# A change to a kernel

A Trainium2 kernel in Tile. Each change is traced through the code before it is run; then its result is given, and at the end why.

## The inputs

From the reference program:

~~~python
D_MODEL = 1024
BATCH = 1
SEQ = 1024
DEPTH = 1
PLE_DIM = 256
N_HEADS = 8
N_KV = 2
HPG = N_HEADS // N_KV
HEAD_DIM = 64
ROT_DIM = HEAD_DIM // 4
ROPE_THETA = 500000.0
CMP_BLOCK = 32
CMP_STRIDE = 16
CMP_HIDDEN = 128
SEL_BLOCK = 64
SEL_TOPK = 16
WINDOW = 512
Q_BLOCK = 128
CONV_CH = 512
CONV_WIDTH = 31
FFN_DIM = 2816
FFN_CONV_WIDTH = 3
EPS = 1e-6
NEG = -1e30
FORCED_SCORE = 1e6
ATT_W = N_HEADS * HEAD_DIM
KV_W = N_KV * HEAD_DIM
IN_COLS = ATT_W + 6 * KV_W + 3 * N_HEADS + 2 * CONV_CH + 2 * D_MODEL
kernel_name = "hybrid_nsa_conformer_convffn_block"
_first_inputs = setup_inputs
_narrow_inputs = setup_inputs
~~~

The reference program's inputs, by name, type and shape:

~~~text
x: float32 [1, 1024, 1024]
p: float32 [1, 1, 1024, 256]
positions: int32 [1, 1024]
norm_mix_g: float32 [1, 1024]
w_in: float32 [1, 1024, 4376]
pe_k: float32 [1, 32, 64]
pe_v: float32 [1, 32, 64]
cmp_k_w1: float32 [1, 2048, 128]
cmp_k_w2: float32 [1, 128, 64]
cmp_v_w1: float32 [1, 2048, 128]
cmp_v_w2: float32 [1, 128, 64]
conv_dw_w: float32 [1, 31, 1, 512]
conv_dw_b: float32 [1, 512]
conv_ln_g: float32 [1, 512]
conv_ln_b: float32 [1, 512]
w_a: float32 [1, 512, 1024]
w_b: float32 [1, 512, 1024]
w_o: float32 [1, 1024, 1024]
norm_ffn_g: float32 [1, 1024]
w_up: float32 [1, 1024, 5632]
ffn_dw_w: float32 [1, 3, 1, 5632]
ffn_dw_b: float32 [1, 5632]
w_down: float32 [1, 2816, 1024]
norm_ple_g: float32 [1, 1024]
w_ple_gate: float32 [1, 1024, 1024]
w_ple_proj: float32 [1, 256, 1024]
norm_final_g: float32 [1024]
~~~

## The kernel

This version passes the check below. Parts that the changes do not touch are left out, as marked.

~~~python
from contextlib import ExitStack
import numpy as np
import concourse.bass as bass
import concourse.tile as tile
from concourse import mybir
from concourse._compat import with_exitstack
F32 = mybir.dt.float32
F32R = mybir.dt.float32r
BF16 = mybir.dt.bfloat16
I32 = mybir.dt.int32
AF = mybir.ActivationFunctionType
OP = mybir.AluOpType
AX = mybir.AxisListType
P = 128
T = 1024
D = 1024
KD = D // P
NCH = T // P
FFN = 2816
# ... lines 20 to 45 left out
def block_kernel(ctx, tc, xT, pT, pos, par_d, w_in, ck1, ck2, cv1, cv2, w_a, w_b, w_o, w_up, w_down,
                 w_pg, w_pp, outT):
    nc = tc.nc
    sb = ctx.enter_context(tc.tile_pool(name="sb", bufs=1))
    dr = ctx.enter_context(tc.tile_pool(name="dr", bufs=1, space=bass.MemoryType.DRAM))
    BUFS = {"sums": 3, "nm": 4, "rr": 3, "H": 4, "M": 4}
    count = [0]
    pools, where = {}, {}
    def open_pool(name, side=None, **bufs):
        pool = tc.tile_pool(name=name, bufs=1, side=side, reuse_waits="tile")
        pools[name] = pool, pool.__enter__(), bufs
        where.update({tag: pools[name][1] for tag in bufs})
        BUFS.update(bufs)
    def close_pool(*names):
        for name in names:
            pool, tiles, bufs = pools.pop(name)
            pool.__exit__(None, None, None)
            for tag in [tag for tag in bufs if where[tag] is tiles]:
                del where[tag]
# ... lines 65 to 74 stand in the diff
        if psum[0] is not None:
            psum[0].__exit__(None, None, None)
        psum[0] = tc.tile_pool(name="ps", bufs=1, space=bass.MemoryType.PSUM, reuse_waits="tile")
        psum[1] = psum[0].__enter__()
        PB.clear()
        PB.update(banks)
    def ps(tag, shape):
        count[0] += 1
        return psum[1].tile(shape, F32, name=f"ps{tag}_{count[0]}", tag="ps" + tag, bufs=PB[tag])
    conv_ps = tc.tile_pool(name="conv_ps", bufs=1, space=bass.MemoryType.PSUM, reuse_waits="tile")
    conv_banks = conv_ps.__enter__()
    psum_banks(A=2, PT=1, F=1)
    def f(ap):
        return ap.bitcast(F32)
    HALF = [slice(0, 512), slice(512, 1024)]
    def split_w(raw, shape, hi_tag="wh", lo_tag="wl", eng=nc.gpsimd):
        hi = t(hi_tag, shape, F32R)
        lo = t(lo_tag, shape, F32R)
        nc.scalar.activation(hi, raw, AF.Copy)
        eng.tensor_tensor(lo, raw, f(hi), op=OP.subtract)
        return hi, lo
    def load_w(src, shape, hi_tag="wh", lo_tag="wl", raw_tag="raw", eng=nc.gpsimd):
        raw = t(raw_tag, shape)
        nc.sync.dma_start(raw, src)
        return split_w(raw, shape, hi_tag, lo_tag, eng)
# ... lines 100 to 103 left out
    def product(pz, w, xh, xl, o=0):
        n = len(xh)
        for k in range(n):
            hi, lo = w[0][:, k, o:o + P], w[1][:, k, o:o + P]
            for s in HALF:
                nc.tensor.matmul(pz[:, s], hi, xh[k][:, s], start=k == 0, stop=False)
                nc.tensor.matmul(pz[:, s], hi, xl[k][:, s], start=False, stop=False)
            for s in HALF:
                nc.tensor.matmul(pz[:, s], lo, xh[k][:, s], start=False, stop=k == n - 1)
    def wcols(w, c0, n, k0=0, k1=KD):
        return w[k0 * P:k1 * P, c0:c0 + n].rearrange("(k p) c -> p k c", p=P)
    par = sb.tile([P, N_PAR], F32, name="par")
    nc.sync.dma_start(par, par_d)
    ident = sb.tile([P, P], F32, name="ident")
    nc.gpsimd.memset(ident, 0.0)
    nc.gpsimd.affine_select(out=ident, in_=ident, pattern=[[-1, P]], compare_op=OP.not_equal, fill=1.0,
# ... lines 120 to 126 stand in the diff
    nc.vector.memset(mhalf, -0.5)
    def rstd_part(sqs, c0, n, tag0="F", tag="PT"):
        cs, s = slice(c0, c0 + n), slice(c0 * P, (c0 + n) * P)
        pt = ps(tag0, [P, n])
        for c in range(n):
            for i, sq in enumerate(sqs):
                nc.tensor.matmul(pt[:, c:c + 1], sq[:, c * P:(c + 1) * P], ones, start=i == 0,
                                 stop=i + 1 == len(sqs))
        first = nc.vector.tensor_scalar(rT[:, cs], pt, 1.0 / D, EPS, op0=OP.mult, op1=OP.add)
        mark = nc.gpsimd.tensor_tensor(rT[:, cs], rT[:, cs], mhalf[:, cs], op=OP.pow)
        pr = ps(tag, [P, n * P])
        for c in range(n):
            nc.tensor.matmul(pr[:, c * P:(c + 1) * P], rT[:, c0 + c:c0 + c + 1].to_broadcast([P, P]), ident,
                             start=True, stop=True)
        return [first, mark, nc.scalar.activation(Rs[:, s], pr, AF.Copy)]
    def rstd(sq, *tags):
        return rstd_part([sq[0]], 0, 4, *tags) + rstd_part([sq[1]], 4, 4, *tags)
    def queued_after(*marks):
        st = ExitStack()
        for m in marks:
            st.enter_context(tc.issue_after(m.ins))
        return st
    def split_gain(j, src, goff, uh, ul):
        g = par[:, goff + j:goff + j + 1]
        hi = nc.scalar.activation(uh, src, AF.Copy, scale=g)
        return hi, nc.vector.scalar_tensor_tensor(ul, src, g, f(uh), op0=OP.mult, op1=OP.subtract)
    def add_sq_half(j, src, sq, hf, eng):
        if j == 0:
            nc.scalar.activation(sq[hf], src[:, HALF[hf]], AF.Square)
        else:
            s = t("PW", [P, 512])
            nc.scalar.activation(s, src[:, HALF[hf]], AF.Square)
            eng.tensor_tensor(sq[hf], sq[hf], s, op=OP.add)
    def new_sq():
        return [t("PW", [P, 512]) for _ in range(2)]
    def add_sq(j, src, sq, *engs):
        for hf in range(2):
            add_sq_half(j, src, sq, hf, engs[hf % len(engs)])
    uh, ul = [], []
    for k in range(KD):
        uh.append(t("U1" if k < 4 else "U2", [P, T], F32R))
        ul.append(t("U1" if k < 4 else "U2", [P, T], F32R))
    sq = new_sq()
    xts, split_marks = [], []
    w_first = load_w(wcols(w_in, C_GLU, P), [P, KD, P])
    for k in range(KD):
        xt = t("H" if k < 4 else "M", [P, T])
        for s in HALF if k < 2 else [slice(0, T)]:
            nc.sync.dma_start(xt[:, s], xT[k * P:(k + 1) * P, s])
            marks = split_gain(k, xt[:, s], O_GMIX, uh[k][:, s], ul[k][:, s])
        xts.append(xt)
        split_marks.append(marks)
        if k == 5:
            w_second = load_w(wcols(w_in, C_GLU + 512, P), [P, KD, P])
# ... lines 181 to 185 left out
    rTh = sb.tile([P, NCH], F32, name="rTh")
    nc.vector.tensor_scalar(rTh, rT, 0.5, None, op0=OP.mult)
    scr = t("Q", [P, T])
    msk = sb.tile([P, 6, P], BF16, name="msk")
# ... lines 190 to 200 left out
    cmask = sb.tile([P, 120], BF16, name="cmask")
    nc.vector.tensor_copy(cmask, cms)
    valid = sb.tile([P, 1], F32, name="valid")
# ... lines 204 to 207 left out
    posi = sb.tile([P, NP], I32, name="posi")
# ... lines 209 to 212 left out
    posf = sb.tile([P, NP], F32, name="posf")
    nc.vector.tensor_copy(posf, posi)
    tg = t("PW", [P, 256])
# ... lines 216 to 218 left out
    cosT = sb.tile([P, NP, 8], F32, name="cosT")
    sinT = sb.tile([P, NP, 8], F32, name="sinT")
# ... lines 221 to 236 left out
    def rope(v, cos, sin, shape, e=nc.vector):
        n = int(np.prod(shape[1:]))
        tm = t("PW", [P, 4, 64])
# ... lines 240 to 248 left out
        lo = (slice(None),) * (len(shape) - 1) + (slice(0, 8),)
        hi = (slice(None),) * (len(shape) - 1) + (slice(8, 16),)
        x1, x2 = v[lo], v[hi]
        e.tensor_tensor(tm[0], x1, cos, op=OP.mult)
        e.tensor_tensor(tm[1], x2, sin, op=OP.mult)
        e.tensor_tensor(tm[2], x2, cos, op=OP.mult)
        e.tensor_tensor(tm[3], x1, sin, op=OP.mult)
        e.tensor_tensor(x1, tm[0], tm[1], op=OP.subtract)
        e.tensor_tensor(x2, tm[2], tm[3], op=OP.add)
    def z_tile(*w):
        pz = ps("A", [P, T])
# ... lines 260 to 262 left out
    def bg(n):
        for _ in range(min(n, len(pending))):
            pending.pop(0)()
# ... lines 266 to 269 left out
    def conv(j, y):
# ... lines 271 to 275 left out
        acc[j] = t("H", [P, T])
        nc.scalar.activation(acc[j], a, AF.Copy)
    cmp_w = {}
    def compress_w(name, w1, tag, ope, h8):
        if h8 == 0:
            cmp_w[name] = [], t("PW", [P, 640])
        ws, kt = cmp_w[name]
        raw = t("M", [P, 8, P])
        nc.sync.dma_start(raw, w1.rearrange("(j p) h -> p j h", p=P)[:, h8 * 8:(h8 + 1) * 8, :])
        ws.append(split_w(raw, [P, 8, P], tag, tag))
        pe = par[:, ope + h8 * 8:ope + h8 * 8 + 8]
        nc.gpsimd.tensor_tensor(raw, raw, pe[:, :, None].to_broadcast([P, 8, P]), op=OP.mult)
        nc.vector.tensor_reduce(kt[:, h8 * 128:(h8 + 1) * 128], raw.rearrange("p j h -> p h j"), AX.X, OP.add)
    W1 = (("k", ck1, "V", O_PEK), ("v", cv1, "K", O_PEV))
    def times_r(dst, pz, early):
        if early:
            nc.scalar.activation(dst, pz, AF.Copy)
            nc.vector.tensor_tensor(dst, dst, Rs, op=OP.mult)
        else:
            nc.vector.tensor_tensor(dst, pz, Rs, op=OP.mult)
    for j in range(4):
        wa = w_first if j == 0 else load_w(wcols(w_in, C_GLU + j * P, P), [P, KD, P])
        pa = z_tile(*wa)
        ya = t("Q", [P, T])
        times_r(ya, pa, j == 0)
        wb = load_w(wcols(w_in, C_GLU + 512 + j * P, P), [P, KD, P]) if j else w_second
        pb = z_tile(*wb)
        yb = t("Q", [P, T])
        times_r(yb, pb, j == 0)
        nc.scalar.activation(yb, yb, AF.Tanh, scale=0.5)
        y = t("PS", [P, T])
        nc.vector.scalar_tensor_tensor(y, yb, 1.0, ya, op0=OP.add, op1=OP.mult)
        conv_y.append(y)
# ... lines 309 to 312 left out
    def ln_half(hf):
        nt = [t("PS", [P, 2, CONV_CH]) for _ in range(2)]
        st = []
        def one(c):
            n = nt[c // 2][:, c % 2, :]
            pt = ps("PT", [P, CONV_CH])
# ... lines 319 to 330 left out
        def back(j):
            pt = ps("PT", [P, 512])
            for c in range(4):
                nc.tensor.transpose(pt[:, c * P:(c + 1) * P], nt[c // 2][:, c % 2, j * P:(j + 1) * P], ident)
            v = t("PW", [P, 512])
            nc.scalar.activation(v, pt, AF.Identity, scale=par[:, O_LG + j:O_LG + j + 1],
                                 bias=par[:, O_LB + j:O_LB + j + 1])
            th = t("PW", [P, 512])
            nc.scalar.activation(th, v, AF.Tanh, scale=0.5)
            nc.vector.scalar_tensor_tensor(v, th, 1.0, v, op0=OP.add, op1=OP.mult)
            nc.sync.dma_start(c_d[j * P:(j + 1) * P, hf * 512:(hf + 1) * 512], v)
        for c in range(4):
            pending.append(lambda c=c: one(c))
        for j in range(4):
            pending.append(lambda j=j: back(j))
    ln_half(0)
    ln_half(1)
    ga_d = dr.tile([D, T], F32, name="ga_d")
    gb_d = dr.tile([D, T], F32, name="gb_d")
    kcmp = sb.tile([P, 2, 64], F32R, name="kcmp")
    vcmp = sb.tile([64, 2, P], F32R, name="vcmp")
    def compress_in(col0):
        pz = z_tile(*load_w(wcols(w_in, col0, P), [P, KD, P]))
        zr = t("Q", [P, T])
        nc.vector.tensor_tensor(zr, pz, Rs, op=OP.mult)
        zv = zr.rearrange("p (m two) -> p two m", two=2)
        x32 = t("M", [P, 2, 512])
        for pr in range(2):
            for g in range(2):
                nc.scalar.activation(x32[pr * 64:(pr + 1) * 64, g, :], zv[g * 64:(g + 1) * 64, pr, :], AF.Copy)
        return x32
    def compress_hidden(x32, tag, wk, bank):
        xh, xl = split_w(x32, [P, 2, 512], tag, tag)
        ws, kt = wk
        pbias = ps("PT", [P, 1])
        phid = ps(bank, [P, N_CMP, 2])
        for j in range(16):
            hi, lo = ws[j // 8]
# ... lines 369 to 375 left out
    def compress(hidden, w2s):
        h1s, ss, w2ts, kvs, pos_ = [], [], [], [], []
        for (phid, pbias, kt), w2 in zip(hidden, w2s):
            h1s.append(kt[:, 128:254].rearrange("p (n g) -> p n g", g=2))
            ss.append(kt[:, 256:382].rearrange("p (n g) -> p n g", g=2))
            w2ts.append(kt[:, 384:448])
            kvs.append(kt[0:64, 512:640].rearrange("p (g d) -> p g d", d=64))
            nc.sync.dma_start(w2ts[-1], w2)
            nc.gpsimd.memset(kvs[-1], 0.0)
        for (phid, pbias, kt), h1, s in zip(hidden, h1s, ss):
# ... lines 386 to 389 left out
        for h1, s in zip(h1s, ss):
            nc.gpsimd.tensor_scalar(s, s, 0.044715, 1.0, op0=OP.mult, op1=OP.add)
            nc.gpsimd.tensor_tensor(s, s, h1, op=OP.mult)
        for h1, s in zip(h1s, ss):
# ... lines 394 to 396 left out
        for h1, w2t, kv in zip(h1s, w2ts, kvs):
            po = ps("PT", [64, 2, 64])
# ... lines 399 to 406 left out
        pk = ps("PT", [P, 2, 64])
        kd = t("PW", [64, 2, 2, 64])
# ... lines 409 to 416 left out
    for j in range(NGA):
        pz = z_tile(*load_w(wcols(w_in, C_GA + j * P, P), [P, KD, P]))
        g_t = t("M", [P, T])
        nc.vector.tensor_tensor(g_t, pz, Rs, op=OP.mult)
        nc.scalar.activation(g_t, g_t, AF.Tanh, scale=0.5)
# ... lines 422 to 427 left out
    psum_banks(PT=2, O=2, F=2)
    gates = sb.tile([P, NCH, 24], F32, name="gates")
    def token_cols(c0, n, tags, evac, nbg=0):
        hs = [load_w(wcols(w_in, c0, n, h * 4, h * 4 + 4), [P, 4, n], *tags) for h in range(2)]
        for c in range(NCH):
            pz = ps("F" if c % 2 else "O", [P, n])
            for k in range(KD):
                wh, wl = hs[k // 4]
                cs = slice(c * P, (c + 1) * P)
# ... lines 437 to 440 left out
    def kv_branch(br, c0, n, tags):
# ... lines 442 to 444 left out
        def evac(c, pz):
# ... lines 446 to 453 left out
            cs = slice(h4 * 4, h4 * 4 + 4)
# ... lines 455 to 464 left out
                pk = ps("PT", [P, 512])
# ... lines 466 to 475 left out
    for g in range(2):
# ... lines 477 to 482 left out
        token_cols(C_Q + g * 256, 256, (("wh", "wl"), ("Q", "PT"))[g], evac_q, 1)
    first_gate = load_w(wcols(w_in, C_GA + NGA * P, P), [P, KD, P])
# ... lines 485 to 488 left out
    psum_banks(S=2, PT=2, O=2, F=2)
    nc.vector.tensor_scalar(gates[:, 0, 0:8], gates[:, 0, 0:8], valid, None, op0=OP.mult)
    oT = [t("H", [P, T]) for _ in range(4)]
# ... lines 492 to 494 left out
    def later(n, fn):
        delayed.setdefault(clock[0] + n, []).append(fn)
    def tick():
        for fn in delayed.pop(clock[0], []):
# ... lines 499 to 501 left out
    def other_matmuls():
        tiles = [(C_GA, j, ga_d) for j in range(NGA, KD)] + [(C_GB, j, gb_d) for j in range(KD)]
        nxt = first_gate
        crs = []
        def c_load():
            j = len(crs)
            cr = t("M" if j % 2 else "raw", [P, T])
            nc.sync.dma_start(cr, c_d[j * P:(j + 1) * P, :])
            crs.append(cr)
        ch, cl = [], []
        def c_split():
            j = len(ch)
            hi, lo = t("U1", [P, T], F32R), t("U1", [P, T], F32R)
            ch.append(hi)
            cl.append(lo)
# ... lines 517 to 522 left out
        for n, (_, j, dst) in enumerate(tiles):
            w = nxt
            for hf in range(2):
                if hf == 0 and n + 1 < len(tiles):
                    jn = tiles[n + 1][0] + tiles[n + 1][1] * P
                    nxt = load_w(wcols(w_in, jn, P), [P, KD, P])
                elif hf == 0:
                    c_load()
                    nxt = load_w(wcols(w_b, 0, 256, 0, 4), [P, 4, 256])
                    c_load()
                pz = ps("F", [P, 512])
                s = slice(hf * 512, (hf + 1) * 512)
                for k in range(KD):
                    for i, (wa, ua) in enumerate(((w[0], uh), (w[0], ul), (w[1], uh))):
# ... lines 537 to 542 left out
                def out(j=j, s=s, pz=pz, dst=dst):
                    g_t = t("M", [P, 512])
                    nc.vector.tensor_tensor(g_t, pz, Rs[:, s], op=OP.mult)
                    def out2():
                        nc.scalar.activation(g_t, g_t, AF.Tanh, scale=0.5)
                        nc.sync.dma_start(dst[j * P:(j + 1) * P, s], g_t)
# ... lines 549 to 551 left out
        for j in range(KD):
            if j % 2 == 0:
                w = nxt
                if j + 2 < KD:
                    nxt = load_w(wcols(w_b, (j + 2) * P, 256, 0, 4), [P, 4, 256])
            b = t("U2", [P, T])
            tb.append(b)
            o = slice((j % 2) * P, (j % 2 + 1) * P)
            for hf in range(2):
                s = slice(hf * 512, (hf + 1) * 512)
                g_t = t("M", [P, 512])
                nc.sync.dma_start(g_t, gb_d[j * P:(j + 1) * P, s])
                pz = ps("F", [P, 512])
                for k in range(4):
                    for i, (wa, ca) in enumerate(((w[0], ch), (w[0], cl), (w[1], ch))):
# ... lines 567 to 570 left out
                nc.vector.scalar_tensor_tensor(b[:, s], g_t, 1.0, pz, op0=OP.add, op1=OP.mult)
# ... lines 572 to 587 left out
    def q_load(c, g):
        qr = t("M", [P, 4, 2, 64])
# ... lines 590 to 593 left out
    def q_prep(c, g):
        qr = Qs[c, g]
        pq = ps("PT", [P, 4, P])
        for h in range(4):
            nc.tensor.transpose(pq[:, h, :], qr[:, h].rearrange("p a d -> p (a d)"), ident)
        Q = Qs[c, g] = t("Q", [P, 4, 2, P], F32R)
        nc.scalar.activation(Q[:, :, 0, :], pq, AF.Copy)
        nc.vector.tensor_tensor(Q[:, :, 1, :], pq, f(Q[:, :, 0, :]), op=OP.subtract)
    def score_steps(c, g, pair):
        steps = []
        for b, br in ((1, "sel"), (2, "win")):
            runs = runs_of(br, c)
            W = len(blocks_of(br, c)) * P
            st = {}
            def step(a, r, br=br, b=b, runs=runs, W=W, st=st):
                Q, K = Qs[c, g], kst[br, g]
                h = 2 * pair + a
                if r == 0:
                    if a == 0:
                        st["sums"] = t("sums", [P, 2])
                    st["p"] = probs[c, g, br, h] = t("PS", [P, T]) if br == "sel" else t("PW", [P, 640])
                    st["nm"] = t("nm", [P, 2])
                p, nm, sums = st["p"], st["nm"], st["sums"]
                i0, n, o, m0 = runs[r]
                pS = ps("S", [P, 512])
                for v in range(2):
                    nc.tensor.matmul(pS[:, :n * P], Q[:, h, v, :], K[:, i0 * P:(i0 + n) * P], start=v == 0,
# ... lines 621 to 627 left out
                def ex():
                    nc.scalar.activation(p[:, :W], p[:, :W], AF.Exp, bias=nm[:, r:r + 1], scale=-1.0,
                                         accum_out=sums[:, a:a + 1])
                later(1, ex)
                if a == 1:
                    def norm():
                        rr = t("rr", [P, 2])
                        nc.vector.reciprocal(rr, sums)
                        for x in range(2):
                            y = probs[c, g, br, 2 * pair + x]
                            i = b * 8 + g * 4 + 2 * pair + x
                            nc.gpsimd.tensor_scalar(y[:, :W], y[:, :W], rr[:, x:x + 1], gates[:, c, i:i + 1],
                                                    op0=OP.mult, op1=OP.mult)
                    later(2, norm)
            for a in range(2):
                for r in range(len(runs)):
                    steps.append(lambda a=a, r=r, step=step: step(a, r))
        return steps
    def cmp_scores(c, g):
        Q = Qs[c, g]
        pS = ps("S", [P, 4, 64])
        for h in range(4):
            for v in range(2):
                nc.tensor.matmul(pS[:, h, :], Q[:, h, v, :], kcmp[:, g, :], start=v == 0, stop=v == 1)
        p = pcs[c, g] = t("M", [P, 4, 64])
# ... lines 653 to 655 left out
        nc.vector.tensor_reduce(nm, p, AX.X, OP.max)
        nc.gpsimd.tensor_tensor(p, p, nm[:, :, None].to_broadcast([P, 4, 64]), op=OP.subtract)
        def b1():
            nc.scalar.activation(p, p, AF.Exp)
        def b2():
            nc.vector.tensor_reduce(sums, p, AX.X, OP.add)
# ... lines 662 to 666 left out
        later(1, b1)
        later(2, b2)
    def cmp_out(c, g):
        pc = pcs[c, g]
        pT_ = ps("PT", [P, 4, P])
        for h in range(4):
            nc.tensor.transpose(pT_[0:64, h, :], pc[:, h, :], ident)
        pt = t("PT", [P, 2, 4, P], F32R)
        nc.scalar.activation(pt[0:64, 0], pT_[0:64], AF.Copy)
        nc.vector.tensor_tensor(pt[0:64, 1], pT_[0:64], f(pt[0:64, 0]), op=OP.subtract)
        def pv():
            pO = pOs[c, g] = ps("O", [P, 4, P])
# ... lines 679 to 681 left out
    def out_steps(c, g, pair):
        todo = [(br, i, kb) for br in ("sel", "win") for i, kb in enumerate(blocks_of(br, c))]
        cols = slice(2 * pair, 2 * pair + 2)
        def step(n):
# ... lines 686 to 688 left out
            pT_ = ps("PT", [P, 2, 2, P])
            for x, (br, i, kb) in enumerate(two):
                for a in range(2):
                    nc.tensor.transpose(pT_[:, x, a, :], probs[c, g, br, 2 * pair + a][:, i * P:(i + 1) * P], ident)
            pt = t("PT", [P, 2, 2, 2, P], F32R)
# ... lines 694 to 696 left out
            def pv():
                pO = pOs[c, g]
                for x, (br, i, kb) in enumerate(two):
# ... lines 700 to 706 left out
        return [lambda n=n: step(n) for n in range(0, len(todo), 2)]
    def flush(c, g):
        pO = pOs[c, g]
        tm = t("M", [64, 4, P])
# ... lines 711 to 759 left out
    psum_banks(A=2, PT=2, O=1, F=1)
    def half_k(j, xh, xl, w):
        pz = ps("A", [P, T])
        product(pz, w, xh, xl, (j % 2) * P)
        return pz
    oh, ol = [], []
    for k in range(4):
        hi, lo = t("K", [P, T], F32R), t("M" if k < 2 else "V", [P, T], F32R)
        nc.scalar.activation(hi, oT[k], AF.Copy)
        nc.vector.tensor_tensor(lo, oT[k], f(hi), op=OP.subtract)
        oh.append(hi)
# ... lines 771 to 779 stand in the diff
        nc.vector.scalar_tensor_tensor(g_t, g_t, 1.0, pz, op0=OP.add, op1=OP.mult)
        nc.gpsimd.tensor_tensor(g_t, g_t, tb[j], op=OP.add)
        hi, lo = t(mtags[2 * j], [P, T], F32R), t(mtags[2 * j + 1], [P, T], F32R)
        nc.scalar.activation(hi, g_t, AF.Copy, scale=0.5)
        nc.vector.scalar_tensor_tensor(lo, g_t, 0.5, f(hi), op0=OP.mult, op1=OP.subtract)
        mh.append(hi)
        ml.append(lo)
# ... lines 787 to 793 stand in the diff
    a_d = dr.tile([FFN, T], F32, name="a_d")
    g_d = dr.tile([FFN, T], F32, name="g_d")
    N1, N2 = HALF
    ops = {}
    def op_hi(name, src):
        o = t(name, [P, 2, 512], F32R)
        nc.scalar.activation(o[:, 0, :], src, AF.Copy)
        return o
    def op_lo(o, src, eng=nc.vector):
        return eng.tensor_tensor(o[:, 1, :], src, f(o[:, 0, :]), op=OP.subtract)
    def x_op(name, src):
        o = op_hi(name, src)
        op_lo(o, src)
        ops.setdefault(name, []).append(o)
    def normed(j, s, pr):
        g = par[:, O_GFFN + j:O_GFFN + j + 1]
        nc.vector.scalar_tensor_tensor(xs[j][:, s], xs[j][:, s], g, pr, op0=OP.mult, op1=OP.mult)
    def rs_sum(sqs, c0):
        pt = ps("X", [P, 4])
        for c in range(4):
            for i, sq in enumerate(sqs):
                nc.tensor.matmul(pt[:, c:c + 1], sq[:, c * P:(c + 1) * P], ones, start=i == 0, stop=i + 1 == len(sqs))
        nc.vector.tensor_scalar(rT[:, c0:c0 + 4], pt, 1.0 / D, EPS, op0=OP.mult, op1=OP.add)
        nc.gpsimd.tensor_tensor(rT[:, c0:c0 + 4], rT[:, c0:c0 + 4], mhalf[:, c0:c0 + 4], op=OP.pow)
    def rs_row(c0):
        pr = ps("R", [P, 512])
        for c in range(4):
            nc.tensor.matmul(pr[:, c * P:(c + 1) * P], rT[:, c0 + c:c0 + c + 1].to_broadcast([P, P]), ident,
                             start=True, stop=True)
        return pr
    rw, W, sraw = {}, {}, {}
    def up_raw(c):
        rw[c] = t(f"r{c % 2}", [P, KD, P]), t(f"r{c % 2}", [P, KD, P])
        nc.sync.dma_start(rw[c][0], wcols(w_up, c * P, P))
        nc.sync.dma_start(rw[c][1], wcols(w_up, (NF + c) * P, P))
        fa, fg = [r.rearrange("p k c -> p (k c)") for r in rw[c]]
        rw[c] = {"A11": fa[:, N1], "A12": fa[:, N2], "A21": fg[:, N1], "A22": fg[:, N2]}
    def up_sum(name, c):
        r = rw[c]
        if name == "S4":
            o = sraw[c, "S2"]
            nc.vector.tensor_tensor(o, r["A12"], o, op=OP.subtract)
        else:
            o = ps("X", [P, 512])
            x, y, op = {"S1": (r["A21"], r["A22"], OP.add), "S3": (r["A11"], r["A21"], OP.subtract),
                        "S2": (sraw.get((c, "S1")), r["A11"], OP.subtract)}[name]
            nc.vector.tensor_tensor(o, x, y, op=op)
        sraw[c, name] = o
    def up_hi(name, c):
        W[c, name] = op_hi(name, sraw[c, name] if name[0] == "S" else rw[c][name])
    def up_lo(name, c):
        if name[0] == "S":
            op_lo(W[c, name], sraw[c, name])
        else:
            op_lo(W[c, name], rw[c][name], nc.gpsimd)
    def up_w(name, c):
        if name[0] == "S":
            up_sum(name, c)
        up_hi(name, c)
        up_lo(name, c)
    xs = [t("H" if j < 4 else "M", [P, T]) for j in range(KD)]
    last_sq = []
# ... lines 856 to 862 stand in the diff
            for k in range(KD):
                mm3(pz, w[0][:, k, :], w[1][:, k, :], mh[k][:, s], ml[k][:, s], k == 0, k == KD - 1)
            nc.vector.tensor_tensor(ht, ht, pz, op=OP.add)
            nc.sync.dma_start(h_d[j * P:(j + 1) * P, s], ht)
            if j == 0:
                nc.scalar.activation(sq, ht, AF.Square)
            else:
                x2 = t("PW", [P, 512])
                nc.scalar.activation(x2, ht, AF.Square)
                if j < KD - 1:
                    to = sq if j < KD - 2 else t("PW", [P, 512])
                    nc.vector.tensor_tensor(to, sq, x2, op=OP.add)
                    sq = to
            if hf == 0 and j == 5:
                up_raw(0)
            if hf == 1 and j == 0:
                up_w("A11", 0)
                up_w("A12", 0)
            if hf == 1 and j == 1:
                rs_sum(last_sq, 0)
                pr = rs_row(0)
                for i in range(KD):
                    normed(i, N1, pr)
# ... lines 886 to 892 stand in the diff
        ph.append(hi)
        pl.append(lo)
    pws = [load_w(wcols(w_pp, 0, 512, 0, 2), [P, 2, 512])]
    def up_product(pz, w, x, first, last):
        w = w.rearrange("p a (k c) -> p a k c", c=P)
# ... lines 898 to 903 left out
    def P1(c):
        B[c, 1] = ps("B1", [P, 512])
        up_product(B[c, 1], W[c, "A11"], ops["B11"], True, False)
    def P5(c):
        B[c, 3] = ps("B3", [P, 512])
        up_product(B[c, 3], W[c, "S1"], ops["T1"], True, False)
    def P6(c):
        B[c, 2] = ps("B2", [P, 512])
        up_product(B[c, 2], W[c, "S2"], ops["T2"], True, False)
    def P2(c):
        up_product(B[c, 1], W[c, "A12"], ops["B21"], False, True)
    def P7(c):
        up_product(B[c, 2], W[c, "S3"], ops["T3"], False, False)
    def P4(c):
        up_product(B[c, 2], W[c, "A22"], ops["T4"], False, True)
    def P3(c):
        up_product(B[c, 3], W[c, "S4"], ops["B22"], False, True)
    def first_tap(c, g):
        cc = c + NF * g
        a = conv_a[c, g] = t("M", [P, T])
        nc.scalar.activation(a, z[c, g], AF.Identity, scale=par[:, O_FW + 3 * cc + 2:O_FW + 3 * cc + 3],
                             bias=par[:, O_FB + cc:O_FB + cc + 1])
    def tap(c, g, i):
        a, v, w = conv_a[c, g], z[c, g], O_FW + 3 * (c + NF * g) + 2 - i
        nc.vector.scalar_tensor_tensor(a[:, i:], v[:, :T - i], par[:, w:w + 1], a[:, i:], op0=OP.mult, op1=OP.add)
        if i == 2:
            nc.sync.dma_start((g_d if g else a_d)[c * P:(c + 1) * P, :], a)
    def add(out, x, y):
# ... lines 932 to 938 stand in the diff
        more = c + 1 < NF
        late = c > 0
        if k == 0:
            P6(c)
            if late:
                if more:
                    up_sum("S1", c + 1)
                    up_hi("S1", c + 1)
                tap(c - 1, 1, 1)
                if more:
                    up_lo("S1", c + 1)
        elif k == 1:
            z[c, 0], z[c, 1] = t("H", [P, T]), t("H", [P, T])
            P2(c) if late else None
            add(z[c, 0][:, N2], zs1[c], B[c, 2])
            if late:
                if more:
                    up_sum("S2", c + 1)
                    up_hi("S2", c + 1)
                first_tap(c - 1, 0)
                if more:
                    up_lo("S2", c + 1)
        elif k == 2:
            P7(c)
            nc.scalar.activation(z[c, 0][:, N1], B[c, 1], AF.Copy)
            if more:
                up_w("A12", c + 1)
            if late:
                tap(c - 1, 1, 2)
        elif k == 3:
            if more:
                P1(c + 1)
            add(z[c, 1][:, N2], zs1[c], B[c, 2])
            add(z[c, 1][:, N2], z[c, 1][:, N2], B[c, 3])
            if late and more:
                up_w("S3", c + 1)
        elif k == 4:
            P4(c)
            if more:
                get_s1(c + 1)
            if c + 2 < NF:
                up_w("A11", c + 2)
            if late:
                tap(c - 1, 0, 1)
        elif k == 5:
            P3(c)
            add(z[c, 1][:, N1], zs1[c], B[c, 2])
            if more:
                up_w("A22", c + 1)
            if late:
                tap(c - 1, 0, 2)
        else:
            if more:
                P5(c + 1)
            add(z[c, 0][:, N2], z[c, 0][:, N2], B[c, 3])
            if late and more:
                up_w("S4", c + 1)
            first_tap(c, 1)
            if c + 3 < NF:
# ... lines 998 to 1009 stand in the diff
        def two():
            nc.gpsimd.tensor_tensor(a, a, g_t, op=OP.mult)
        def three():
            nc.scalar.activation(hi, a, AF.Copy, scale=0.5)
            nc.vector.scalar_tensor_tensor(lo, a, 0.5, f(hi), op0=OP.mult, op1=OP.subtract)
        return (hi, lo), [one, two, three]
    with tc.manual_schedule(engines={nc.tensor.engine, nc.scalar.engine, nc.vector.engine, nc.gpsimd.engine}):
        pzs = {}
        def p_mm(j):
            pzs[j] = ps("A", [P, T])
            product(pzs[j], pws[j // 4], ph, pl, (j % 4) * P)
        def p_out(j):
            for s in HALF:
                o = t("PW", [P, 512])
                nc.scalar.activation(o, pzs[j][:, s], AF.Copy)
                nc.sync.dma_start(pp_d[j * P:(j + 1) * P, s], o)
# ... lines 1026 to 1103 stand in the diff
        extras = {(0, 0): [L(up_w, "A11", 1), L(t4, 0), L(t4, 1)],
                  (0, 1): [L(t4_lo, 0), L(t4, 2), L(t4_lo, 1)], (0, 2): [L(t4, 3), L(t4_lo, 2), L(t4_lo, 3)],
                  (0, 3): [L(b22, 0), L(b22, 1), L(b22_lo, 0), L(b22, 2), L(b22_lo, 1)],
                  (0, 4): [L(b22, 3), L(b22_lo, 2), L(b22_lo, 3), L(up_w, "S1", 1)],
                  (0, 5): [L(up_w, "S2", 1)], (0, 6): [L(up_w, "S3", 1), L(up_w, "S4", 1)]}
# ... lines 1109 to 1126 stand in the diff
        c = NF - 1
        tap(c, 1, 1)
        first_tap(c, 0)
# ... lines 1130 to 1178 stand in the diff
    vl = [t("X", [P, T], F32R) for j in range(KD)]
    for pieces in passes:
        for j in range(KD):
            down(ws, prev[1], j, [tokens(piece) for piece in pieces])
            for piece in pieces:
                s = tokens(piece)
                split_gain(j, h[j][:, s], O_GPLE, vh[j][:, s], vl[j][:, s])
                x2 = t("PW", [P, piece[1] * P]) if j else sq3[piece]
# ... lines 1187 to 1189 left out
    def final(j, pieces):
        s = slice(pieces[0][0] * P, (pieces[-1][0] + pieces[-1][1]) * P)
        g = par[:, O_GFIN + j:O_GFIN + j + 1]
        nc.vector.scalar_tensor_tensor(h[j][:, s], h[j][:, s], g, Rs[:, s], op0=OP.mult, op1=OP.mult)
        nc.sync.dma_start(outT[j * P:(j + 1) * P, s], h[j][:, s])
    for pieces in passes:
# ... lines 1196 to 1202 stand in the diff
                nc.sync.dma_start(pp, pp_d[j * P:(j + 1) * P, s])
                pz = ps("A", [P, m])
                for k in range(KD):
                    mm3(pz, w[0][:, k, :], w[1][:, k, :], vh[k][:, s], vl[k][:, s], k == 0, k == KD - 1)
                if j == 0 and piece[0] < 6:
                    rstd_part([sq3[piece]], *piece)
                elif j == 3 and piece == (4, 2):
                    rstd_part([sq3[6, 2]], 6, 2)
                g_t = t("g", [P, m])
                x2 = t("g", [P, m]) if j else sq4[piece]
                nc.vector.tensor_tensor(g_t, pz, Rs[:, s], op=OP.mult)
                nc.scalar.activation(g_t, g_t, AF.Tanh, scale=0.5)
                nc.vector.scalar_tensor_tensor(g_t, g_t, 1.0, pp, op0=OP.add, op1=OP.mult)
                mark = nc.vector.scalar_tensor_tensor(h[j][:, s], g_t, 0.5, h[j][:, s], op0=OP.mult, op1=OP.add)
                nc.scalar.activation(x2, h[j][:, s], AF.Square)
                if 0 < j < KD - 1:
                    nc.vector.tensor_tensor(sq4[piece], sq4[piece], x2, op=OP.add)
                if j == KD - 1:
                    rstd_part([sq4[piece], x2], *piece)
            if pieces is passes[1]:
                with queued_after(mark):
                    final(j, passes[0])
# ... lines 1225 to 1231 stand in the diff
    import concourse.bacc as _bacc
    from concourse.bass_utils import run_bass_kernel_spmd as _run
    def cols(v):
        return np.asarray(v).reshape(-1, P).T
    def taps(w, k):
        w = np.asarray(w).reshape(k, -1, P)
# ... lines 1238 to 1242 left out
    ins = [("xT", np.asarray(x)[0].T), ("pT", np.asarray(p)[0, 0].T), ("pos", np.asarray(positions)[0]),
           ("par", packed), ("w_in", w_in[0]), ("ck1", cmp_k_w1[0]), ("ck2", cmp_k_w2[0]),
           ("cv1", cmp_v_w1[0]), ("cv2", cmp_v_w2[0]), ("w_a", w_a[0]), ("w_b", w_b[0]), ("w_o", w_o[0]),
           ("w_up", w_up[0]), ("w_down", w_down[0]), ("w_pg", w_ple_gate[0]), ("w_pp", w_ple_proj[0])]
    nc = _bacc.Bacc("TRN2", target_bir_lowering=False, num_devices=1)
    arrays, args = {}, []
    for name, a in ins:
        a = np.ascontiguousarray(a)
        arrays[f"in_{name}"] = a
        args.append(nc.dram_tensor(f"in_{name}", a.shape, mybir.dt.from_np(a.dtype), kind="ExternalInput").ap())
    args.append(nc.dram_tensor("outT", (D, T), F32, kind="ExternalOutput").ap())
# ... lines 1254 to 1257 left out
~~~

## The check

Each version is built for the chip and then run in the instruction-level simulator with its race detector on. The run must end, and the outputs must be finite and agree with the reference within bounds. A version can fail by a data race, a semaphore race, a deadlock, NaN or inf, wrong values, a read of memory that it has not written, or a refusal by the build. The simulator fills memory that was never written with NaN and refuses most reads of bytes that still belong to an earlier tile. Tile gives a tile its slot at its first write; tiles of one tag take their slots in the order in which the code first writes them, while other ready work may be reordered; a deadlock over slots is found when the kernel is built. The race detector takes semaphore waits and drains, with what follows from them, as order. Queue order serves between TensorE's matmuls and transposes, except in the row-tile case below; on another engine it does not order a compute instruction's write after an earlier compute instruction's read, whatever the distance. It also counts as data races, when nothing orders them, two engines on one PSUM bank and 32-partition quadrant, reads included; two matmuls from different row tiles of one tiling mode into one bank and quadrant; and two Pool instructions in which different Q7 cores both read or both write the same 16 partitions, the cores being counted from each operand's start partition. A wait on an engine's compute instruction covers its earlier compute instructions. Most reads of SBUF or PSUM bytes last written under another tensor's name are refused, padding included.

## Change 1, to the kernel above

~~~diff
--- before.py
+++ after.py
@@ -65,10 +65,11 @@
     def t(tag, shape, dt=F32):
         count[0] += 1
         return where.get(tag, sb).tile(shape, dt, name=f"{tag}_{count[0]}", tag=tag, bufs=BUFS.get(tag, 1))
-    open_pool("a1", U1=8, PS=4, Q=2, PT=2)
+    open_pool("wp", raw=2, PW=4, wh=2, wl=2)
+    open_pool("a1", U1=8, PS=4, Q=2, PT=2, Rs=1)
     open_pool("a4", "right", V=4)
     open_pool("a3", "right", U2=8)
-    open_pool("a2", "right", K=4, raw=2, PW=4, wh=2, wl=2)
+    open_pool("a2", "right", K=4)
     PB = {}
     psum = [None, None]
     def psum_banks(**banks):
@@ -120,7 +121,7 @@
                             base=0, channel_multiplier=1)
     ones = sb.tile([P, 1], F32, name="ones")
     nc.vector.memset(ones, 1.0)
-    Rs = sb.tile([P, T], F32, name="Rs")
+    Rs = t("Rs", [P, T])
     rT = sb.tile([P, NCH], F32, name="rT")
     rTs = sb.tile([P, NCH], F32, name="rTs")
     mhalf = sb.tile([P, NCH], F32, name="mhalf")
@@ -771,9 +772,12 @@
         ol.append(lo)
     mtags = ["PS"] * 4 + ["Q"] * 2 + ["PT"] * 2 + ["U1"] * 8
     mh, ml = [], []
+    first_wo = []
     for j in range(KD):
         if j % 2 == 0:
             w = load_w(wcols(w_a, j * P, 256, 0, 4), [P, 4, 256])
+        if j >= KD - 2:
+            first_wo.append(load_w(wcols(w_o, (j - KD + 2) * P, P), [P, KD, P]))
         pz = half_k(j, oh, ol, w)
         g_t = t("M", [P, T])
         nc.sync.dma_start(g_t, ga_d[j * P:(j + 1) * P, :])
@@ -787,7 +791,7 @@
     close_pool("a2", "a3", "a4")
     open_pool("bw", "right", r0=2, A11=1, A12=1)
     open_pool("x1", "right", B11=4, B21=4)
-    open_pool("a2", "right", K=4, raw=2, PW=4, wh=2, wl=2)
+    open_pool("a2", "right", K=4)
     psum_banks(A=2, R=1, Q=1, X=2)
     h_d = dr.tile([D, T], F32, name="h_d")
     pp_d = dr.tile([D, T], F32, name="pp_d")
@@ -856,7 +860,7 @@
     for hf, s in enumerate(HALF):
         sq = ps("Q", [P, 512])
         for j in range(KD):
-            w = load_w(wcols(w_o, j * P, P), [P, KD, P])
+            w = first_wo.pop(0) if first_wo else load_w(wcols(w_o, j * P, P), [P, KD, P])
             ht = xs[j][:, s]
             nc.sync.dma_start(ht, xT[j * P:(j + 1) * P, s])
             pz = ps("A", [P, 512])
@@ -886,7 +890,7 @@
                     x_op("B11" if i < 4 else "B21", xs[i][:, N1])
         last_sq = [sq, x2]
     close_pool("a1")
-    open_pool("b1", T1=4, T2=4, S1=1, S2=1, S3=1, S4=1, A22=1, r1=2, s1=2)
+    open_pool("b1", T1=4, T2=4, T3=4, S1=1, S2=1, S3=1, S4=1, A22=1)
     ph, pl = [], []
     for k in range(2):
         hi, lo = load_w(pT[k * P:(k + 1) * P, :], [P, T], "K", "K")
@@ -932,7 +936,7 @@
         nc.vector.tensor_tensor(out, x, y, op=OP.add)
     zs1 = {}
     def get_s1(c):
-        zs1[c] = t("s1", [P, 512])
+        zs1[c] = t("PW", [P, 512])
         nc.scalar.activation(zs1[c], B[c, 1], AF.Copy)
     prod, slots = {1: P1, 2: P2, 3: P3, 4: P4, 5: P5, 6: P6, 7: P7}, 7
     def slot(c, k, extra):
@@ -998,12 +1002,12 @@
                 up_raw(c + 3)
         for e in extra:
             e()
-    def hidden(c, tags):
+    def hidden(c, tags, eng=nc.sync):
         tf, tth, tfs = tags
         a, g_t, th = t(tf, [P, T]), t(tf, [P, T]), t(tth, [P, T])
         hi, lo = t(tfs, [P, T], F32R), t(tfs, [P, T], F32R)
-        nc.sync.dma_start(g_t, g_d[c * P:(c + 1) * P, :])
-        nc.sync.dma_start(a, a_d[c * P:(c + 1) * P, :])
+        eng.dma_start(g_t, g_d[c * P:(c + 1) * P, :])
+        eng.dma_start(a, a_d[c * P:(c + 1) * P, :])
         def one():
             nc.scalar.activation(th, g_t, AF.Tanh, scale=0.5)
             nc.vector.scalar_tensor_tensor(a, th, 1.0, a, op0=OP.add, op1=OP.mult)
@@ -1026,78 +1030,82 @@
         p_mm(0)
         for name in ("S1", "S2"):
             up_w(name, 0)
+        rs_sum(last_sq, 4)
         pws.append(load_w(wcols(w_pp, 512, 512, 0, 2), [P, 2, 512]))
-        up_raw(1)
         p_mm(1)
-        rs_sum(last_sq, 4)
-        up_hi("A22", 0)
+        pr = rs_row(4)
+        p_out(0)
         up_w("S3", 0)
-        p_out(0)
-        up_w("S4", 0)
-        op_lo(W[0, "A22"], rw[0]["A22"])
         p_mm(2)
-        pr = rs_row(4)
         p_out(1)
-        p_mm(3)
         def t1_raw(i):
+            normed(i, N2, pr)
             t1[i] = ps("X", [P, 512])
             nc.vector.tensor_tensor(t1[i], xs[i][:, N2], xs[i][:, N1], op=OP.subtract)
-        def x_hi(name, src):
-            ops.setdefault(name, []).append(op_hi(name, src))
-        t1 = {}
-        normed(0, N2, pr)
-        t1_raw(0)
-        x_hi("T1", t1[0])
-        for i in range(4):
-            if i < 3:
-                normed(i + 1, N2, pr)
-                t1_raw(i + 1)
-                x_hi("T1", t1[i + 1])
+            x_hi("T1", t1[i])
+        def t1_lo(i):
             op_lo(ops["T1"][i], t1[i])
-            if i == 1:
-                p_out(2)
-                p_mm(4)
-        p_out(3)
-        p_mm(5)
+        def x_hi(name, src, tag=None):
+            ops.setdefault(name, []).append(op_hi(tag or name, src))
         def t2_raw(i):
             x1, x2 = xs[i], xs[i + 4]
             normed(i + 4, N2, pr)
             nc.vector.tensor_tensor(x1[:, N2], x2[:, N2], x1[:, N2], op=OP.subtract)
             nc.vector.tensor_tensor(x1[:, N1], x1[:, N2], x1[:, N1], op=OP.add)
             x_hi("T2", x1[:, N1])
+        def t2_lo(i):
+            op_lo(ops["T2"][i], xs[i][:, N1])
+        t1 = {}
+        t1_raw(0)
+        t1_raw(1)
+        p_mm(3)
+        p_out(2)
+        t1_lo(0)
+        t1_raw(2)
+        t1_lo(1)
+        p_mm(4)
+        t1_raw(3)
+        p_out(3)
+        t1_lo(2)
+        t1_lo(3)
+        up_w("S4", 0)
+        p_mm(5)
+        p_out(4)
         t2_raw(0)
-        for i in range(4):
-            if i < 3:
-                t2_raw(i + 1)
-            op_lo(ops["T2"][i], xs[i][:, N1])
-            if i == 1:
-                p_out(4)
-                p_mm(6)
-            if i == 3:
-                p_out(5)
-                p_mm(7)
-        up_raw(2)
+        t2_raw(1)
+        p_mm(6)
+        p_out(5)
+        t2_lo(0)
+        t2_raw(2)
+        t2_lo(1)
+        p_mm(7)
         p_out(6)
+        t2_raw(3)
+        t2_lo(2)
+        t2_lo(3)
         p_out(7)
+        up_hi("A22", 0)
+        op_lo(W[0, "A22"], rw[0]["A22"])
         close_pool("a2")
-        open_pool("b2", T3=4, T4=4, B22=4)
+        open_pool("b2", "right", r1=2, T4=2)
+        up_raw(1)
         psum_banks(B1=2, B2=2, B3=2, X=2)
-        P1(0)
-        get_s1(0)
-        P5(0)
-        P2(0)
-        late = []
         for i in range(4):
             x_hi("T3", xs[i][:, N2])
+        P1(0)
+        P5(0)
+        get_s1(0)
+        P2(0)
         for i in range(4):
             op_lo(ops["T3"][i], xs[i][:, N2])
+        up_raw(2)
         def t4(i):
             nc.vector.tensor_tensor(xs[i + 4][:, N1], xs[i + 4][:, N1], xs[i][:, N1], op=OP.subtract)
-            x_hi("T4", xs[i + 4][:, N1])
+            x_hi("T4", xs[i + 4][:, N1], ("T4", "T4", "raw", "raw")[i])
         def t4_lo(i):
             op_lo(ops["T4"][i], xs[i + 4][:, N1])
         def b22(i):
-            x_hi("B22", xs[i + 4][:, N2])
+            x_hi("B22", xs[i + 4][:, N2], ("wh", "wh", "wl", "wl")[i])
         def b22_lo(i):
             op_lo(ops["B22"][i], xs[i + 4][:, N2])
         L = lambda g, *v: lambda: g(*v)
@@ -1109,18 +1117,19 @@
         x0, x1 = NF - 1, NF - 2
         groups = [list(range(g0, min(g0 + FG, NF))) for g0 in range(0, NF, FG)]
         first_fs, first_ws, steps = [], [], []
-        def first_hidden(c):
-            fs, st = hidden(c, ("T1", "S1", "B11"))
+        def first_hidden(c, *tags):
+            fs, st = hidden(c, tags)
             first_fs.append(fs)
             steps.extend(st)
         def step(n):
             for _ in range(n):
                 steps.pop(0)()
-        def first_down(c):
-            first_ws.append(load_w(w_down[c * P:(c + 1) * P, :], [P, D], "T2", "T2", "r0"))
-        extras.update({(x0, 0): [L(first_hidden, 0), L(step, 1)], (x0, 1): [L(first_hidden, 1), L(step, 1), L(first_down, 0)],
-                       (x0, 2): [L(step, 1)], (x0, 3): [L(step, 1)], (x0, 4): [L(first_down, 1)],
-                       (x0, 5): [L(step, 1)], (x0, 6): [L(step, 1)]})
+        def first_down(c, eng):
+            first_ws.append(load_w(w_down[c * P:(c + 1) * P, :], [P, D], "T2", "T2", "T1", eng))
+        extras.update({(x1, 3): [L(first_hidden, 0, "r0", "A11", "B11")], (x1, 4): [L(step, 1)], (x1, 5): [L(step, 1)],
+                       (x1, 6): [L(step, 1), L(first_hidden, 1, "T1", "S1", "B11")],
+                       (x0, 1): [L(step, 1), L(first_down, 0, nc.vector)], (x0, 3): [L(step, 1)],
+                       (x0, 4): [L(first_down, 1, nc.vector)], (x0, 5): [L(step, 1)]})
         for c in range(NF):
             for k in range(slots):
                 slot(c, k, extras.get((c, k), []))
@@ -1130,49 +1139,70 @@
         tap(c, 1, 2)
         tap(c, 0, 1)
         tap(c, 0, 2)
-    psum_banks(O=8)
-    h = []
-    for j in range(KD):
-        h.append(t("H" if j < 4 else "M", [P, T]))
-        nc.sync.dma_start(h[j], h_d[j * P:(j + 1) * P, :])
-    def down_weights(cs, *tags):
-        return [load_w(w_down[c * P:(c + 1) * P, :], [P, D], *tags) for c in cs]
-    def down(ws, fs, j, parts):
-        js = slice(j * P, (j + 1) * P)
-        pds = [ps("O", [P, s.stop - s.start]) for s in parts]
-        n = len(ws)
-        for i in range(n):
+        psum_banks(O=8)
+        h = [None] * KD
+        def down_mm(ws, fs, j, parts):
+            js = slice(j * P, (j + 1) * P)
+            pds = [ps("O", [P, s.stop - s.start]) for s in parts]
+            n = len(ws)
+            for i in range(n):
+                for s, pd in zip(parts, pds):
+                    nc.tensor.matmul(pd, ws[i][0][:, js], fs[i][0][:, s], start=i == 0, stop=False)
+                    nc.tensor.matmul(pd, ws[i][0][:, js], fs[i][1][:, s], start=False, stop=False)
+                for s, pd in zip(parts, pds):
+                    nc.tensor.matmul(pd, ws[i][1][:, js], fs[i][0][:, s], start=False, stop=i == n - 1)
+            return pds
+        def down_add(pds, j, parts):
             for s, pd in zip(parts, pds):
-                nc.tensor.matmul(pd, ws[i][0][:, js], fs[i][0][:, s], start=i == 0, stop=False)
-                nc.tensor.matmul(pd, ws[i][0][:, js], fs[i][1][:, s], start=False, stop=False)
-            for s, pd in zip(parts, pds):
-                nc.tensor.matmul(pd, ws[i][1][:, js], fs[i][0][:, s], start=False, stop=i == n - 1)
-        for s, pd in zip(parts, pds):
-            nc.vector.tensor_tensor(h[j][:, s], h[j][:, s], pd, op=OP.add)
-    for j in range(KD):
-        down(first_ws, first_fs, j, HALF)
-    close_pool("x1", "bw", "b2", "b1")
-    open_pool("c1", "right", F=4, PW=4, g=2)
-    open_pool("c2", X=16, fs=8, dw=6, th=1, raw=2)
-    def all_hidden(cs):
-        out = []
-        for c in cs:
-            fs, steps = hidden(c, ("F", "th", "fs"))
-            for s in steps:
-                s()
-            out.append(fs)
-        return out
-    for cs in groups[1:-1]:
-        fs = all_hidden(cs)
-        ws = down_weights(cs, "dw", "dw")
-        for j in range(KD):
-            down(ws, fs, j, HALF)
-    prev = groups[-1], all_hidden(groups[-1])
+                nc.vector.tensor_tensor(h[j][:, s], h[j][:, s], pd, op=OP.add)
+        def down(ws, fs, j, parts, early=lambda: None):
+            pds = down_mm(ws, fs, j, parts)
+            early()
+            down_add(pds, j, parts)
+        def next_group(cs, tags):
+            eng = nc.scalar if cs[0] == groups[1][0] else nc.sync
+            (fa, a), (fb, b) = [hidden(c, ("F", "th", "fs"), eng) for c in cs]
+            raws = [t("raw", [P, D]) for c in cs]
+            for c, raw in zip(cs, raws):
+                eng.dma_start(raw, w_down[c * P:(c + 1) * P, :])
+            ws = []
+            def weights(i):
+                ws.append(split_w(raws[i], [P, D], *tags[i]))
+            def both(*g):
+                return lambda: [x() for x in g]
+            steps = [a[0], both(a[1], b[0]), both(a[2], b[1]), lambda: weights(0), b[2], lambda: weights(1)]
+            return (fa, fb), ws, steps
+        fs, ws = first_fs, first_ws
+        order = (0, 1, 4, 5, 2, 3, 6, 7)
+        for g, cs in enumerate(groups[:-1]):
+            if g == 0:
+                for j in order:
+                    h[j] = t("M" if j in (4, 5, 6, 7) else "H", [P, T])
+                    nc.sync.dma_start(h[j], h_d[j * P:(j + 1) * P, :])
+            else:
+                nxt = next_group(groups[g + 1], (("X", "X"),) * 2 if g + 1 < len(groups) - 1 else (("dw", "dw"), ("g", "g")))
+            if g == 0:
+                for j in order[:4]:
+                    down(ws, fs, j, HALF)
+                pds = [down_mm(ws, fs, j, HALF) for j in order[4:]]
+                close_pool("b2", "x1", "bw", "b1")
+                open_pool("c1", "right", F=4, g=2)
+                open_pool("c2", X=16, fs=8, dw=2, th=1)
+                nxt = next_group(groups[1], (("X", "X"),) * 2)
+                for i, st in enumerate(nxt[2]):
+                    st()
+                    if i < 4:
+                        down_add(pds[i], order[4 + i], HALF)
+            else:
+                for i, j in enumerate(order):
+                    down(ws, fs, j, HALF, nxt[2][i] if i < len(nxt[2]) else lambda: None)
+            fs, ws = nxt[:2]
+        prev = groups[-1], fs
     passes = [[(0, 4), (4, 2)], [(6, 2)]]
     def tokens(piece):
         return slice(piece[0] * P, (piece[0] + piece[1]) * P)
     psum_banks(A=3, O=3, PT=1, F=1)
-    ws = down_weights(prev[0], "dw", "dw")
+    Rs = t("th", [P, T])
     sq3 = new_sq()
     sq3 = {(0, 4): sq3[0], (4, 2): sq3[1][:, 0:256], (6, 2): sq3[1][:, 256:512]}
     vh = [t("X", [P, T], F32R) for j in range(KD)]
@@ -1196,7 +1226,7 @@
         sq4 = {piece: t("PW", [P, piece[1] * P]) for piece in pieces}
         for j in range(KD):
             eng = nc.vector if pieces is passes[1] and j % 2 else nc.gpsimd
-            w = load_w(wcols(w_pg, j * P, P), [P, KD, P], "dw", "dw", eng=eng)
+            w = load_w(wcols(w_pg, j * P, P), [P, KD, P], eng=eng)
             for piece in pieces:
                 s, m = tokens(piece), piece[1] * P
                 pp = t("F", [P, m])
@@ -1225,7 +1255,7 @@
     for j in range(KD):
         final(j, passes[1])
     psum[0].__exit__(None, None, None)
-    close_pool("c1", "c2")
+    close_pool("c1", "c2", "wp")
 def kernel(x, p, positions, norm_mix_g, w_in, pe_k, pe_v, cmp_k_w1, cmp_k_w2, cmp_v_w1, cmp_v_w2, conv_dw_w,
            conv_dw_b, conv_ln_g, conv_ln_b, w_a, w_b, w_o, norm_ffn_g, w_up, ffn_dw_w, ffn_dw_b, w_down,
            norm_ple_g, w_ple_gate, w_ple_proj, norm_final_g):
~~~

### Trace

Step 1. The hunks, in order.
- Pools: new left pool `wp` (raw=2, PW=4, wh=2, wl=2) is opened below `a1`. `a1` gains Rs=1 and `a2` keeps only K=4.
- `Rs` becomes `t("Rs", [P, T])`.
- `first_wo`: two w_o loads are moved into the w_a loop at j=6 and 7, tags raw/wh/wl, and popped in the w_o loop.
- Second `a2` is K=4. `b1` gets T3=4 and loses r1 and s1.
- `get_s1` uses PW. `hidden` takes a DMA engine.
- Manual block: `rs_sum(last_sq, 4)`, `rs_row(4)`, S3, S4, the T1/T2 chains and `p_out` are reordered. `b2` is right-side with r1=2, T4=2. T4 also uses raw, and B22 uses wh/wl.
- Extras: `first_hidden` starts in chunk x1, and `first_down` uses raw tag T1 with nc.vector.
- Down projection moves inside the manual block with `next_group`; `c1` and `c2` are resized.
- `Rs = t("th", ...)`, w_pg weights in wh/wl, and `wp` closed last.

Step 2. Space. A [P, T] F32 tile is 4 KiB. `wp` is 8.75 + 10 (4 × 640 × 4 B) + 8.75 + 8.75 = 36.25 KiB; `a1` is 32+16+8+8+4 = 68. The right side is 16+32+16 = 64 KiB. H and M add 32, giving 200.25 KiB before small tiles. The old layout held the same tiles, with Rs in `sb`. Later, `b1` is 48+20 = 68, `bw`+`x1`+`b2` is 16+32+16 = 64, and `c1`+`c2` is 24+108 = 132 = 68+64. The peak stays that of the passing first phase.

Step 3. Do the pools close in stack order? Right side: a4, a3, a2 close as a2, a3, a4; then bw, x1, a2 becomes bw, x1, b2, closed as `"b2", "x1", "bw"`. Left side: wp, a1, then wp, b1, then wp, c2. Each close takes the top of its side.

Step 4. Does `first_wo` lock the wh slots? At j=6, w_a takes slot A and first_wo[0] takes slot B. At j=7, first_wo[1] needs slot A, still read by `half_k(7)` later in the code. This part is outside the manual block, so the matmuls of `half_k(7)` may go ahead while the copy waits; they need oh/ol, w and an A bank, none of which depends on first_wo[1]. No cycle forms. Shapes [P, KD, P] match `w[0][:, k, :]`.

Step 5. Rs after `close_pool("a1")`: the next users are `rstd_part` and the last passes, after `Rs = t("th", [P, T])`. `rstd_part` is a closure over the same local, so it sees the new tile, and it writes a piece's columns at j=0 before `nc.vector.tensor_tensor(g_t, pz, Rs[:, s], ...)` for piece[0] < 6; piece (6,2) is written at j=3 of the first pass. That closes it.

Step 6. The manual block: `tc.manual_schedule(engines={tensor, scalar, vector, gpsimd})`. These four engines follow the code's order. Banks are `psum_banks(A=2, R=1, Q=1, X=2)`, an unchanged context line: 4+1+1+2 = 8 banks, with two X slots.
- `up_w("S1", 0)`: `o = ps("X", [P, 512])`, S1 in X slot 0, read by `op_hi`, `op_lo` and the S2 sum.
- `up_w("S2", 0)`: X slot 1. The tile stays in `sraw[0, "S2"]`, since S4 does `o = sraw[c, "S2"]` and writes it in place.
- `rs_sum(last_sq, 4)`: pt in X slot 0 after S1's last read. Its vector `tensor_scalar` is the last reader.

Step 7. Continue. `p_mm(1)` takes the second A slot. `pr = rs_row(4)` takes R, freed by the half-0 `normed` calls. `p_out(0)` uses two PW. `up_w("S3", 0)` takes X slot 0 after pt, and its `op_lo` frees it. `p_mm(2)` reuses A after `p_out(0)`. All of these have earlier releasers. Is the matmul operand `last_sq` in SBUF? At j=6 `to` is `t("PW", ...)` and x2 is PW, so yes.

Step 8. Now `t1_raw(0)`: `t1[0] = ps("X", [P, 512])`, first written by the vector subtract. X slot 1 is still S2, slot 0 is free after S3, so t1[0] takes slot 0. `x_hi` copies it on ScalarE.
Next is `t1_raw(1)`: a second `ps("X")`, first written by nc.vector. Which slot is free?
- Slot 0 holds t1[0]; its last reader is `op_lo(ops["T1"][0], t1[0])` in `t1_lo(0)`, called after `p_mm(3)` and `p_out(2)`, later on the same VectorE stream.
- Slot 1 holds S2; its last accessors are in `up_w("S4", 0)`, now placed after `t1_lo(3)`, also later on VectorE.

Step 9. Does S4 still run somewhere earlier? The diff deletes `up_w("S4", 0)` after `p_out(0)`, and the only remaining chunk-0 call is the one after `t1_lo(3)`. The old order ran S4 before T1, so both X slots were free for the pair t1[i], t1[i+1]. The new order needs three X tiles at once: S2, t1[0], t1[1]. Could another engine release one? Both missing readers are VectorE instructions (`op_lo` defaults to nc.vector, and the S4 sum is nc.vector). VectorE's next instruction in order is the write of t1[1]. It waits for instructions behind itself.

Step 10. Could the scheduler pull `t1_lo(0)` ahead? Outside the block it could; inside, the vector engine is in the listed set, and the fixed order is what the block asks for. The cycle does not depend on timing.

Step 11. Remaining places, briefly. `first_down(..., nc.vector)` passes nc.vector only to the subtract; its DMA remains `nc.sync.dma_start(raw, src)`. `next_group` issues from scalar or sync, and the Trainium skill's DMA page gives both as hardware-DGE issuers. It unpacks two chunks; FG is defined in an unseen line, though `first_hidden` 0 and 1 fit FG=2. S2's input pair has one PSUM operand (`sraw` S1) and one SBUF operand, so the two-PSUM-inputs rule in the PSUM page is kept. In the chunk loop, X holds at most S2 plus one other sum, which fits two.

Step 12. Weighing. Space, the Rs lifetime and `first_wo` close. The X tag does not: with X=2, the first write of t1[1] on VectorE waits for `t1_lo(0)` or `up_w("S4", 0)`, both later on VectorE. This is certain on every schedule that keeps the manual order and would be found while building. The forecast is a deadlock over PSUM slots.

Verdict before the run: it deadlocks (chance of passing: 4 in 100).

### Result

The version deadlocked.

~~~text
DeadlockException: Deadlock detected!
Tile r0_1752_9106 (needed by I-9108, InstDMACopy from kernel.py::831) is waiting for a slot of tag 'r0' of pool 'bw' (bufs=2); all of that tag's slots are held by r0_1619_8347, r0_1620_8348.
Tile psX_1714_8892 (needed by I-8893, InstTensorTensor from kernel.py::1044) is waiting for a slot of tag 'psX' of pool 'ps' (bufs=2); all of that tag's slots are held by psX_1697_8816, psX_1712_8887.
Tile psA_1721_8922 (needed by I-8923, InstMatmult from kernel.py::110) is waiting for a slot of tag 'psA' of pool 'ps' (bufs=2); all of that tag's slots are held by psA_1709_8867, psA_1716_8896.
If the tiles on a line above must be live at the same time, raise bufs= for their tag or give some of them another tag.
  line 1284, in kernel: with tile.TileContext(nc, schedule_with_timeline_sim=True) as tc:
~~~

## Trying a fix

Steps 8 and 9 found this fault. psX_1714_8892 is t1[1], whose first write is I-8893; psX_1697_8816 is S2 and psX_1712_8887 is t1[0]. The r0 and psA lines are knock-on waits of chunk 2's raw tile and p_mm(4). S4 must end S2's life before t1_raw(1).

~~~diff
--- before.py
+++ after.py
@@ -1037,4 +1037,5 @@
         p_out(0)
         up_w("S3", 0)
+        up_w("S4", 0)
         p_mm(2)
         p_out(1)
@@ -1069,5 +1070,4 @@
         t1_lo(2)
         t1_lo(3)
-        up_w("S4", 0)
         p_mm(5)
         p_out(4)
~~~

S4 overwrites S2's bank in place and is last read by its own op_hi and op_lo, so both X slots are free for t1[0] and t1[1]. After that t1_lo(0) precedes t1_raw(2) and t1_lo(1) precedes t1_raw(3), so two slots suffice. No SBUF tag grows. The remaining risk is a fault hidden behind this one, in the reused T1, r0 and raw slots or in the down projection now inside the manual block. Chance of passing: 80 in 100.

The patched version passed the check.

The pass confirms that restoring S4 ahead of T1 is enough, and that the w_o loads, reused slots and down projection pass as the change wrote them; the patched version was not run on a chip. The patch cures the fault and adds no wait beyond the need. Moving S4 is not the only cure, though the fix said that S4 must come first: with S2 still live, calling each `t1_lo(i)` before `t1_raw(i + 1)` would let the T1 tiles share the other X slot one at a time. It gives up only S4's late place, so S4 again stands between S3 and `p_mm(2)`. The changed order of T1, T2 and `p_out` stays.

## Why change 1 failed

The rule comes from the message and the code: a slot is never freed for a waiter if even one remaining use of the tile in it must follow that waiter in an engine's fixed order. A sum that a later step overwrites in place (`o = sraw[c, "S2"]`) holds its slot until that step's last reader. Before the change, S4 stood ahead of the T1 chain, so S2's slot was free in time and the pair of T1 tiles had both slots.

On a chip. The build stops while the instructions are being ordered, so no program exists and nothing reaches a chip.

The trace in hindsight. Steps 8 to 10 decided it, and their argument holds: both slots are taken, and both releases lie later on VectorE. One detail of step 9 is wrong: after the write of t1[0], VectorE's next instruction is that of `normed(1, N2, pr)`, and the write of t1[1] follows it. That instruction frees neither slot, so the cycle is the same.

The result settles the question of step 10 whether the scheduler could pull `t1_lo(0)` forward: it did not. The pass of the patched version bears out step 4, since the build found no deadlock over the slots of the two early w_o loads. It also agrees with the space and Rs steps (2, 5). Step 11 rests on FG from an unprinted line, and the pass agrees with its reading of two chunks per group.

To carry over. When work is reordered inside a manually scheduled block, list for each PSUM tag the tiles still live at every new first write, counting a sum that a later step overwrites in place as live until that step's last reader. If together with the new tile they exceed the tag's slots, check whether all the remaining uses of one of them can finish without waiting for the new write, whether directly or through the fixed order of any engine. If that holds for none of them, the build deadlocks.
